# A change to a kernel

A Trainium2 kernel in raw Bass for eight cores. Each change is traced through the code before it is run; then its result is given, and at the end why.

## The inputs

From the reference program:

~~~python
D_MODEL = 1024
BATCH = 1
SEQ = 512
DEPTH = 2
DEC_BATCH = 8
DEC_SEQ = 4
PAST_LEN = 4096
PAGE_SIZE = 128
N_EVEN = (DEPTH + 1) // 2
N_ODD = DEPTH // 2
D_A = D_MODEL // 2
CONV_W = 31
D_B = D_MODEL // 2
POOL_WINDOWS = (2, 4, 8, 16)
N_POOL_GROUPS = len(POOL_WINDOWS)
POOL_G = D_B // N_POOL_GROUPS
MAX_WIN = max(POOL_WINDOWS)
D_C = D_MODEL
H_C = 8
DH_C = D_C // H_C
CHUNK = 128
D_FF = 4 * D_MODEL
N_MOD = 6
EPS = 1e-6
kernel_name = "hybrid_conv_pool_gmlp_decoder_step"
_drawn_inputs = setup_inputs
def setup_inputs(seed: int = 0) -> dict:
    key = jax.random.key(seed)
    ks = iter(jax.random.split(key, 40))
    f32 = jnp.float32
    nrm = lambda shape, s: jax.random.normal(next(ks), shape, f32) * s
    gain = lambda shape: 1.0 + nrm(shape, 0.1)
    return {
        "x_prompt": nrm((BATCH, SEQ, D_MODEL), 1.0),
        "x_sample": nrm((DEC_BATCH, DEC_SEQ, D_MODEL), 1.0),
        "c_prompt": nrm((BATCH, D_MODEL), 1.0),
        "c_sample": nrm((DEC_BATCH, D_MODEL), 1.0),
        "state_conv": nrm((N_EVEN, DEC_BATCH, CONV_W - 1, D_A), 0.5),
        "state_pool": nrm((N_EVEN, DEC_BATCH, MAX_WIN - 1, D_B), 1.0),
        "w_ada": nrm((DEPTH, D_MODEL, N_MOD * D_MODEL), 0.5 * D_MODEL ** -0.5),
        "b_ada": nrm((DEPTH, N_MOD * D_MODEL), 0.1),
        "g_mix": gain((DEPTH, D_MODEL)),
        "g_ffn": gain((DEPTH, D_MODEL)),
        "w_in_ab": nrm((N_EVEN, D_MODEL, 2 * D_A + D_B), D_MODEL ** -0.5),
        "w_dw": nrm((N_EVEN, CONV_W, D_A), CONV_W ** -0.5),
        "b_dw": nrm((N_EVEN, D_A), 0.02),
        "g_conv_ln": gain((N_EVEN, D_A)),
        "b_conv_ln": nrm((N_EVEN, D_A), 0.02),
        "w_pool": nrm((N_EVEN, N_POOL_GROUPS, POOL_G, POOL_G), POOL_G ** -0.5),
        "s_pool": gain((N_EVEN, D_B)),
        "w_out_ab": nrm((N_EVEN, D_A + D_B, D_MODEL), (D_A + D_B) ** -0.5),
        "w_in_c": nrm((N_ODD, D_MODEL, 2 * D_C), D_MODEL ** -0.5),
        "g_v_ln": gain((N_ODD, D_C)),
        "b_v_ln": nrm((N_ODD, D_C), 0.02),
        "w_spatial": nrm((N_ODD, H_C, CHUNK, CHUNK), CHUNK ** -0.5),
        "b_spatial": gain((N_ODD, H_C, CHUNK)),
        "w_out_c": nrm((N_ODD, D_C, D_MODEL), D_C ** -0.5),
        "w_ffn1": nrm((DEPTH, D_MODEL, D_FF), D_MODEL ** -0.5),
        "w_ffn2": nrm((DEPTH, D_FF, D_MODEL), D_FF ** -0.5),
        "g_final": gain((D_MODEL,)),
    }
def setup_inputs(seed=0):
    import zlib
    import numpy as np
    out = dict(_drawn_inputs(seed))
    spreads = {}
    factors = {'b_dw': 8.0, 'g_conv_ln': 3.177, 'b_conv_ln': 23.103, 'b_v_ln': 2.96, 's_pool': 2.822}
    for name, (base, spread) in spreads.items():
        noise = np.random.default_rng([zlib.crc32(name.encode()), seed]).standard_normal(out[name].shape)
        drawn = base * np.exp(spread * noise) if base else spread * noise
        out[name] = __import__('jax').numpy.asarray(drawn.astype(out[name].dtype))
    for name, factor in factors.items():
        out[name] = (out[name] * factor).astype(out[name].dtype)
    return out
~~~

## The kernel

This version passes the check below. Parts that the changes do not touch are left out, as marked.

~~~python
from contextlib import ExitStack
import numpy as np
import concourse.bass as bass
from concourse import mybir
ALU = mybir.AluOpType
ACT = mybir.ActivationFunctionType
F32 = mybir.dt.float32
F32R = mybir.dt.float32r
CORES = 8
P = 128
D = 1024
KT = D // P
SEQ, BATCH_S, SEQ_S = 512, 8, 4
PROMPT_CORES = SEQ // P
ROLES = (0, 4, 1, 5, 2, 6, 3, 7)
CORE_OF = [ROLES.index(role) for role in range(CORES)]
SEQS = BATCH_S // (CORES - PROMPT_CORES)
DA = D // 2
AT = DA // P
TAPS = 31
HIST = TAPS - 1
# ... lines 22 to 27 stand in the diff
EPS = 1e-6
NMOD = 6
SH1, SC1, GT1, SH2, SC2, GT2 = range(NMOD)
KINDS = {SH1: 0, SC1: 1, SH2: 2, SC2: 3}
HALO = 32
SPLIT = 32
CONDS = 32
# ... lines 35 to 37 left out
GROUPS = 4
GW = D // GROUPS
BANK = 512
BLOCK = 2 * D
PITCH = BLOCK + 64
ROWS = 2 * P
RING = 11
AHEAD = 3
HALVES = 4
DVE_TILES = AT - 2
# ... lines 48 to 52 left out
V_BADA = 4 * KT
V_BDW = V_BADA + 2 * len(KINDS) * KT
V_WDW = V_BDW + AT
V_GCLN = V_WDW + TAPS * AT
V_BCLN, V_SPOOL = V_GCLN + AT, V_GCLN + 2 * AT
# ... lines 58 to 61 left out
C_SEL = 0
# ... lines 63 to 67 left out
C_ALL = C_HIST + 2 * P
N_X, N_HALO, N_CONV, N_FFN0, N_ODD, N_V, N_FFN1, N_FINAL = range(8)
class Own:
    def __init__(self, eng, sem):
        self.eng, self.sem, self.n = eng, sem, 0
    def step(self, instruction):
        instruction.then_inc(self.sem, 1)
        self.n += 1
    def after(self):
        self.eng.wait_ge(self.sem, self.n)
def transposed_behind(order):
    return {order.index(("ffn2", layer, q, 0)) - 2: q for layer in (order[0][1],) for q in range(QUARTERS)}
def ffn_order(layer):
    steps = [("ffn1", 0), ("ffn1", 1), ("ffn2", 0), ("ffn1", 2), ("ffn2", 1), ("ffn1", 3), ("ffn2", 2), ("ffn2", 3)]
    return [(name, layer, q, c) for name, q in steps for c in range(4)]
def stream_order():
    def ada(layer, *kinds):
        return [("ada", layer, i, c) for i in kinds for c in range(4)]
# ... lines 86 to 99 stand in the diff
    uses = [(("ada", 0, SC1), "F1"), (("xt", N_X, 0), "T0"), (("xt", N_X, 1), "T1"), (("ada", 0, SH1), "Y"),
            ("halo_t", "F0"),
            ("in_ab", "F0"), ("in_ab_halo", "Y"), ("in_pool", "F1"),
            ("a_t", "T1"), ("a_halo_t", "F0"), ("conv_pe", "F0"), ("pool_d", "F1"),
            ("pool_mix", "Y"), (("ada", 0, SH2), "T1"), ("conv_t", "T0"), (("ada", 0, SC2), "F1"),
            ("conv_n", "F0"), (("ada", 0, GT1), "T1"), ("out_ab", "Y"), (("gate", 0, GT1), "F1"),
            (("ada", 0, GT2), "F0"), (("ada", 1, SH1), "F1"),
            (("xt", N_FFN0, 0), "T0"), (("xt", N_FFN0, 1), "T1"), (("gate", 0, GT2), "Y")]
    def ffn(layer):
        f, t = (lambda q: (("f", layer, q), f"F{q % 2}")), (lambda q: [(("ft", layer, q, b), f"T{b}") for b in range(2)])
        return [f(0), f(1), *t(0), (("ffn", layer), "Y"), f(2), *t(1), f(3), *t(2), *t(3)]
    uses += ffn(0)
    uses += [("g_v", "F1"), (("ada", 1, SC1), "F0"), ("b_v", "F1"), (("xt", N_ODD, 0), "T0"), (("xt", N_ODD, 1), "T1"),
             ("g_final", "Y"), (("ada", 1, GT1), "F1"),
# ... lines 114 to 121 stand in the diff
        count[region] = count.get(region, 0) + 1
    return of
USE_OF = psum_uses()
def last_block(name):
    if name == "out_ab":
        return BLOCK_OF[(name, OUT_AB_ORDER[-1])]
    if name in ("in_ab", "in_v", "in_u", "out_c"):
        return BLOCK_OF[(name, 3)]
    if name == "in_ab_halo":
# ... lines 131 to 136 stand in the diff
        return BLOCK_OF[("ffn1", *name[1:], 3)]
    if name[0] == "ffn":
        return BLOCK_OF[("ffn2", name[1], QUARTERS - 1, 3)]
    return None
def full_counts():
    count, of = {}, {}
    for name, (region, _) in USE_OF.items():
        if last_block(name) is None:
# ... lines 145 to 157 left out
FIRST, SECOND_BANK = slice(0, BANK), slice(BANK, D)
GATED = ("out_ab", ("ffn", 0), "out_c", ("ffn", 1))
XN_OF = {n: i for i, n in enumerate((N_X, N_HALO, N_CONV, N_FFN0, N_ODD, N_FFN1))}
def decoder_step(nc, I, O):
    ctx = ExitStack()
    with ctx:
        def sb(name, shape, dt=F32, where=ctx):
            return where.enter_context(nc.sbuf_tensor(name, shape, dt))
        def sem(name):
            return ctx.enter_context(nc.semaphore(name))
        raw = sb("raw", [P, RING, BLOCK])
# ... lines 169 to 171 left out
        xn = sb("xn", [P, D])
# ... lines 173 to 175 left out
        gates = sb("gates", [P, 2, D])
        gate_rows = sb("gate_rows", [P, 2, GW])
# ... lines 178 to 182 left out
        slot = sb("slot", [P, C_ALL])
        cT = sb("cT", [P, KT, CONDS])
# ... lines 185 to 200 left out
        with ExitStack() as zone:
            r = sb("r", [P, 2, D], where=zone)
            ft_hi = sb("ft_hi", [P, KT, P], F32R, where=zone)
            ft_lo = sb("ft_lo", [P, KT, P], F32R, where=zone)
            u = sb("u", [P, D], where=zone)
            v = sb("v", [P, D], where=zone)
        rows = broad[0:1, :, :]
        conv_n = acc.rearrange("p j c -> p (j c)")
        pool_diag = gates.rearrange("p g (n c) -> p (g n) c", c=P)
        affine, affine_sig = sig.rearrange("p (j t) -> p j t", j=AT), d
        c_rows = early[:, E_C:E_C + 2 * KT].rearrange("p (k v) -> p k v", v=2)
        vec, ident = early[:, E_VEC:E_VEC + V_ALL], early[:, E_IDENT:E_IDENT + P]
        hist_halo = slot[:, C_HIST:C_HIST + 2 * P].rearrange("p (v n) -> p v n", v=2)
        g_v, b_v, g_final = [broad[:, i, :] for i in range(3)]
# ... lines 215 to 220 stand in the diff
        block_used, hi_ready = sem("block_used"), sem("hi_ready")
        lo_ready = sem("lo_ready")
        early_loaded, x_loaded, halo_loaded = sem("early_loaded"), sem("x_loaded"), sem("halo_loaded")
        slot_loaded = sem("slot_loaded")
        rows_loaded, hist_loaded, bias_loaded = sem("rows_loaded"), sem("hist_loaded"), sem("bias_loaded")
        pool_w_loaded, ws_loaded = sem("pool_w_loaded"), sem("ws_loaded")
        const_ready, zeroed, ws_masked = sem("const_ready"), sem("zeroed"), sem("ws_masked")
        dve_step, act_step = sem("dve_step"), sem("act_step")
# ... lines 229 to 234 stand in the diff
        piece_made, piece_hi, piece_lo = sem("piece_made"), sem("piece_hi"), sem("piece_lo")
        sig_ready, tok_ready, a_ready, conv_step = sem("sig_ready"), sem("tok_ready"), sem("a_ready"), sem("conv_step")
        diag_ready, diag_used = sem("diag_ready"), sem("diag_used")
        pool_diag_ready, pool_diag_used = sem("pool_diag_ready"), sem("pool_diag_used")
        d_ready, affine_ready = sem("d_ready"), sem("affine_ready")
        relu_ready, square_ready = sem("relu_ready"), sem("square_ready")
        u_ready, v_ready, y_ready = sem("u_ready"), sem("v_ready"), sem("y_ready")
        out_ready = [sem(f"out_ready{b}") for b in range(2)]
        y_stored, state_stored, v_stored = sem("y_stored"), sem("state_stored"), sem("v_stored")
        def at(name):
            return region[USE_OF[name][0]]
        def full(eng, name):
            n = last_block(name)
            if n is None:
                eng.wait_ge(psum_full[USE_OF[name][0]], FULL_OF[name])
            else:
                eng.wait_ge(block_used, n + 1)
        def raw_landed(eng, n):
            eng.wait_ge(raw_full[n % RING], 16 * (n // RING + 1))
        def parts_ready(eng, s, half):
            eng.wait_ge(lo_ready, 2 * s + half + 1)
        def freed(name):
            return psum_free[USE_OF[name][0]]
        def wide(ap):
            return ap.rearrange("p b n -> p (b n)")
        block = ctx.enter_context(nc.Block())
        @block.sync
        def _(sp):
            def slot_free(n):
                before = n - RING
                if before < 0:
                    return
                if ORDER[before] in SPLIT_OF and ORDER[before][0] not in ("in_ab", "in_pool"):
                    parts_ready(sp, SPLIT_OF[ORDER[before]], 1)
                else:
                    sp.wait_ge(block_used, before + 1)
            def stream(lo, hi):
                for n in range(lo, hi):
                    slot_free(n)
                    sp.dma_start(raw[:, n % RING, :], I["stream"][n, :, 0:BLOCK]).then_inc(raw_full[n % RING], 16)
            sp.dma_start(early[:, :], I["early"]).then_inc(early_loaded, 16)
            stream(0, 1)
            sp.dma_start(x[:, :], I["x"]).then_inc(x_loaded, 16)
            stream(1, 2)
            sp.dma_start(x_halo[:, :], I["x_halo"]).then_inc(halo_loaded, 16)
            stream(2, RING)
            sp.dma_start(slot[:, :], I["slot"]).then_inc(slot_loaded, 16)
            sp.wait_ge(zeroed, 2)
            sp.dma_start(hist[0:LOADED, :], I["hist"]).then_inc(hist_loaded, 16)
            stream(RING, RING + 3)
            for g in range(GROUPS):
                sp.dma_start(gate_bias[32 * g:32 * g + 2, :, :], I["gate_bias"][g]).then_inc(bias_loaded, 16)
            sp.dma_start(w_pool[:, :, :], I["w_pool"]).then_inc(pool_w_loaded, 16)
# ... lines 288 to 298 stand in the diff
        @block.gpsimd
        def _(pool):
            g = nc.gpsimd
            g.memset(cT[:, :, :], 0.0).then_inc(const_ready, 1)
            g.memset(eps[:, :], EPS).then_inc(const_ready, 1)
            g.memset(ones[:, :], 1.0).then_inc(const_ready, 1)
            g.memset(hist[:, :], 0.0).then_inc(zeroed, 1)
# ... lines 306 to 314 left out
            g.dma_start(O["state"][0:LOADED, :], hist[0:LOADED, :]).then_inc(state_stored, 16)
            g.dma_start(O["state"][LOADED:LOADED + TAIL, :], hist[P - TAIL:P, :]).then_inc(state_stored, 16)
            g.dma_start(O["state_halo"], hist_halo[:, :, :]).then_inc(state_stored, 16)
# ... lines 318 to 321 left out
            g.dma_start(O["v"], v[0:LOADED, :]).then_inc(v_stored, 16)
        @block.tensor
        def _(pe):
            def take(name):
                r_name, n = USE_OF[name]
                if n:
                    pe.wait_ge(psum_free[r_name], n)
                return region[r_name]
            def give(name, mm):
                mm.then_inc(psum_full[USE_OF[name][0]], 1)
            def piece_ready(name):
                pe.wait_ge(piece_lo, PIECE_OF[name] + 1)
            def transposes(name, src, rows_in):
                out = take(name)
                for i, ap in enumerate(src):
                    mm = nc.tensor.transpose(out[0:ap.shape[1], 0, i * rows_in:(i + 1) * rows_in], ap,
# ... lines 338 to 343 left out
            def broadcast(name, i):
                out = take(name)
                for b in range(2):
                    mm = nc.tensor.matmul(out[:, b, :], ones[:, :], rows[:, i, b * BANK:(b + 1) * BANK], start=True, stop=True)
                give(name, mm)
            def ada(layer, i, lo=0, hi=4):
                out = take(("ada", layer, i)) if lo == 0 else at(("ada", layer, i))
                for c in range(lo, hi):
                    n = BLOCK_OF[("ada", layer, i, c)]
                    raw_landed(pe, n)
                    for kk in range(2):
                        k = 2 * c + kk
# ... lines 356 to 362 stand in the diff
                out = take(("gate", layer, i))
                pe.wait_ge(gate_rows_ready, n + 1)
                for grp in (0, 2, 1, 3):
                    if grp == 1:
                        pe.wait_ge(gate_half, n + 1)
                    part = slice(32 * grp, 32 * grp + 32)
                    mm = nc.tensor.matmul(out[:, grp // 2, grp % 2 * GW:(grp % 2 + 1) * GW], slot[part, C_SEL:C_SEL + P],
                                          gate_rows[part, n % 2, :], start=True, stop=True, skip_group_check=True)
# ... lines 371 to 376 stand in the diff
                for half in range(2):
                    parts_ready(pe, s, half)
                    n = (2 * s + half) % HALVES
                    w = (w_hi[:, n, :], w_lo[:, n, :])
                    for piece in range(2):
                        b, kk = (half, piece) if by_bank else (piece, half) if banks == 2 else (0, 2 * half + piece)
                        for i, (a, c) in enumerate(((0, 0), (0, 1), (1, 0))):
                            mm = nc.tensor.matmul(out[:, b, :], act[a][:, k0 + kk, :], w[c][:, piece * BANK:(piece + 1) * BANK],
                                                  start=(first and kk == 0 and i == 0),
                                                  stop=(last and kk == 4 // banks - 1 and i == 2), skip_group_check=True)
                    if half == 0:
                        mm.then_inc(half_used, 1)
                    elif signal:
                        mm.then_inc(block_used, 1)
            def halo_product(name, out, k0, parts, first, last):
# ... lines 392 to 394 left out
                for kk in range(kts):
                    for grp in range(GROUPS):
                        mm = nc.tensor.matmul(out[32 * grp:32 * grp + 32, 0:parts * P], h_halo[:, k0 + kk, :], w[:, kk, grp],
                                              start=(first and kk == 0), stop=(last and kk == kts - 1), skip_group_check=True)
                mm.then_inc(block_used, 1)
# ... lines 400 to 405 left out
            def ffn(layer, norm):
# ... lines 407 to 457 left out
            def convolve(lo, hi):
                for tap in range(lo, hi):
                    first = HALO - HIST + tap
                    for bank, tile, matrix, n, ready, used in (
# ... lines 462 to 464 left out
                        mm = nc.tensor.matmul(conv[:, bank, 0:P], matrix[:, tap % n, :], a_ext[:, tile, first:first + P],
                                              start=(tap == 0), stop=(tap == TAPS - 1), skip_group_check=True)
                        if tap < TAPS - 1:
                            mm.then_inc(used, 1)
# ... lines 469 to 474 left out
            for i in range(AT):
                cols = slice(DA + i * P, DA + (i + 1) * P)
                nc.tensor.matmul(out[:, 0, i * P:(i + 1) * P], hist[:, cols], slot[:, C_BAND + i * P:C_BAND + (i + 1) * P],
                                 start=True, stop=False, skip_group_check=True)
                mm = nc.tensor.matmul(out[:, 0, i * P:i * P + REACH], hist_halo[:, 1, :],
                                      slot[:, C_BAND_HALO + i * REACH:C_BAND_HALO + (i + 1) * REACH], start=False, stop=True,
                                      skip_group_check=True)
# ... lines 482 to 486 left out
            for i in range(AT):
                mm = nc.tensor.matmul(out[:, 0, i * P:(i + 1) * P], w_pool[:, i, :], d[:, i, :], start=True, stop=True,
                                      skip_group_check=True)
# ... lines 490 to 498 left out
            for bank in range(2):
                for j in range(AT):
                    mm = nc.tensor.transpose(out_n[:, bank, j * P:(j + 1) * P], conv_n[:, j * P:(j + 1) * P], ident)
# ... lines 502 to 535 left out
            for i in range(HEADS):
                mm = nc.tensor.matmul(out[:, i // 4, i % 4 * P:(i % 4 + 1) * P], ws_t[:, i, :], v[:, i * P:(i + 1) * P],
                                      start=True, stop=True, skip_group_check=True)
            give("spatial", mm)
            gate(1, GT1, 2)
            ada(1, SH2, 0, 3)
            pe.wait_ge(y_ready, 1)
            for b in range(2):
                transposes(("yt", b), [u[:, k * P:(k + 1) * P] for k in range(4 * b, 4 * b + 4)], P)
            ada(1, SH2, 3, 4)
            piece_ready(("yt", 1))
            projection("out_c", (h_hi, h_lo))
# ... lines 548 to 556 stand in the diff
            sc = nc.scalar
            def half_hi(name, half):
                n, s = BLOCK_OF[name], SPLIT_OF[name]
                if s >= 2 and half == 0:
                    act.wait_ge(half_used, s - 1)
                elif s >= 2:
                    act.wait_ge(block_used, SPLITS[s - 2] + 1)
                raw_landed(act, n)
                sc.activation(w_hi[:, (2 * s + half) % HALVES, :], raw[:, n % RING, half * D:(half + 1) * D], ACT.Copy)\
# ... lines 566 to 575 left out
            def std(norm):
                rows_in = HALO if norm == N_HALO else P
                act.wait_ge(var_ready, STD_OF[norm] + 1)
                sc.activation(stat[0:rows_in, norm, 15:16], stat[0:rows_in, norm, 14:15], ACT.Sqrt,
                              bias=eps[0:rows_in, :]).then_inc(std_ready, 1)
# ... lines 581 to 586 left out
            def made_hi(dst, src, name):
                if name in MADE_OF:
                    act.wait_ge(piece_made, MADE_OF[name] + 1)
                sc.activation(dst, src, ACT.Copy).then_inc(piece_hi, 1)
            def norm_pieces_hi(layer, norm, sh, sc_):
# ... lines 592 to 595 left out
                for k in range(4, KT):
                    for c, (lo, hi) in enumerate(((0, SPLIT), (SPLIT, P))):
                        own.step(sc.activation(h[:, k, lo:hi], at(name)[:, 0, k % 4 * P + lo:k % 4 * P + hi], ACT.Identity,
                                               bias=shift[:, k, c:c + 1], scale=scale[:, k, c:c + 1]))
# ... lines 600 to 608 left out
            def copy_out(dst, name, signal=None):
                full(act, name)
                sc.activation(dst, wide(at(name)), ACT.Copy).then_inc(freed(name), 1)
            def ffn_hi(layer, lo, hi):
                for name in ffn_order(layer)[lo:hi]:
                    weights_hi(name)
            def diagonals(lo, hi):
                for tap in range(lo, hi):
# ... lines 617 to 619 left out
                    sc.activation(diag[:, tap % ACT_DIAGS, :], ident, ACT.Copy, scale=vec[:, w:w + 1]).then_inc(diag_ready, 1)
            def ffn(layer):
                order = ffn_order(layer)
                behind = transposed_behind(order)
                for n in range(len(order)):
# ... lines 625 to 628 left out
                    if name == "ffn1" and c == 3:
                        f = ("f", layer, q)
                        full(act, f)
                        if layer or q >= 2:
                            before = (layer, q - 2) if q >= 2 else (layer - 1, q + 2)
                            act.wait_ge(psum_full["T1"], FULL_OF[("ft", *before, 1)])
                        elif q == 0:
                            act.wait_ge(state_stored, 16 * 3)
                        sc.activation(r[:, q % 2, :], wide(at(f)), ACT.Relu).then_inc(relu_ready, 1)
                        act.wait_ge(relu_ready, layer * QUARTERS + q + 1)
                        act.sem_inc(freed(f), 1)
                        sc.activation(r[:, q % 2, :], r[:, q % 2, :], ACT.Square).then_inc(square_ready, 1)
# ... lines 641 to 643 left out
            sc.activation(c_sig[:, :, :], c_rows[:, :, :], ACT.Sigmoid).then_inc(c_sigmoid, 1)
# ... lines 645 to 655 left out
            sc.activation(sig[:, :], at("in_ab")[:, 1, :], ACT.Sigmoid).then_inc(sig_ready, 1)
            sc.activation(sig_halo[:, :], at("in_ab_halo")[:, 0, P:2 * P], ACT.Sigmoid).then_inc(sig_ready, 1)
# ... lines 658 to 663 left out
            sc.activation(a_ext[:, :, 0:HALO], at("a_halo_t")[:, 0, 0:AT * HALO].rearrange("p (j t) -> p j t", j=AT),
                          ACT.Copy).then_inc(a_ready, 1)
# ... lines 666 to 670 left out
            sc.activation(d[:, :, :], at("pool_d")[:, 0, :].rearrange("p (j t) -> p j t", j=AT), ACT.Copy).then_inc(d_ready, 1)
# ... lines 672 to 688 left out
            for j in range(AT):
                sc.activation(affine_sig[:, j, :], at("conv_n")[:, 0, j * P:(j + 1) * P], ACT.Sigmoid,
                              bias=vec[:, V_BCLN + j:V_BCLN + j + 1], scale=vec[:, V_GCLN + j:V_GCLN + j + 1])\
# ... lines 692 to 708 left out
            copy_out(g_final, "g_final")
            four_hi("in_v")
            four_hi("in_u")
            std(N_V)
            full(act, "in_u")
            sc.activation(u[:, :], wide(at("in_u")), ACT.Copy).then_inc(u_ready, 1)
            act.wait_ge(u_ready, 1)
            act.sem_inc(freed("in_u"), 1)
            copy_out(gates[:, 0, :], ("gate", 1, GT1))
            psum_pieces_hi(h_hi, [("yt", 0), ("yt", 1)])
# ... lines 719 to 728 stand in the diff
                cols = slice(b * BANK, (b + 1) * BANK)
                own.step(sc.activation(xn[:, cols], x[:, cols], ACT.Square, scale=D ** -0.5, accum_out=squares[b]))
                own.after()
                if b == 0:
                    own.step(sc.activation(with_eps, squares[0], ACT.Identity, bias=eps[:, :]))
            own.after()
            sc.activation(stat[:, N_FINAL, 15:16], squares[1], ACT.Sqrt, bias=with_eps).then_inc(added_ready, 1)
# ... lines 736 to 741 stand in the diff
            dv = nc.vector
            def half_lo(name, half):
                n, s = BLOCK_OF[name], SPLIT_OF[name]
                dve.wait_ge(hi_ready, 2 * s + half + 1)
                buf = (2 * s + half) % HALVES
                dv.tensor_tensor(w_lo[:, buf, :], raw[:, n % RING, half * D:(half + 1) * D],
                                 w_hi[:, buf, :].bitcast(F32), ALU.subtract).then_inc(lo_ready, 1)
            def weights_lo(name):
                for half in range(2):
                    half_lo(name, half)
# ... lines 752 to 762 left out
            def mean_square(norm, rows_in=P):
                joined(norm, 2, rows_in)
                mean, var, out = [stat[0:rows_in, norm, i:i + 1] for i in (12, 13, 14)]
                dv.scalar_tensor_tensor(out, mean, mean, var, ALU.mult, ALU.add).then_inc(var_ready, 1)
            def variance(norm, halves):
                moments(norm, halves)
                joined(norm, len(halves))
                dv.tensor_copy(stat[:, norm, 14:15], stat[:, norm, 13:14]).then_inc(var_ready, 1)
# ... lines 771 to 778 left out
            def normalise(norm, dst, src, rows_in=P):
                dv.tensor_scalar(dst, src, inverse_root(norm, rows_in), None, ALU.mult).then_inc(xn_ready, 1)
            def modulation(layer, i):
                name, kind = ("ada", layer, i), KINDS[i]
                full(dve, name)
                own.after()
                dv.transpose(mod_t.rearrange("p k c -> p (k c)"), at(name)[:, 0, 0:GW]).then_inc(freed(name), 1)
                dve.wait_ge(freed(name), USE_OF[name][1] + 1)
                dst = mod[:, layer, kind]
                bias = vec[:, V_BADA + (layer * len(KINDS) + kind) * KT:][:, 0:KT].unsqueeze(2).broadcast_to([P, KT, 2])
# ... lines 789 to 794 left out
            def gate(layer, i, n):
                name = ("ada", layer, i)
                full(dve, name)
                dv.tensor_tensor(gate_rows[:, n % 2, :], at(name)[:, 0, 0:GW], gate_bias[:, n, :], ALU.add)\
                  .then_inc(gate_rows_ready, 1)
                dve.wait_ge(gate_rows_ready, n + 1)
                dve.sem_inc(freed(name), 1)
# ... lines 802 to 818 left out
            def piece(dst_lo, src, dst_hi, name):
                dve.wait_ge(piece_hi, PIECE_OF[name] + 1)
                return dv.tensor_tensor(dst_lo, src, dst_hi.bitcast(F32), ALU.subtract).then_inc(piece_lo, 1)
            def norm_pieces_lo(norm):
                for b in range(2):
                    k = slice(4 * b, 4 * b + 4)
                    piece(h_lo[:, k, :], h[:, k, :], h_hi[:, k, :], (norm, b))
            def psum_pieces_lo(lo, hi, names):
                for b, name in enumerate(names):
                    k = slice(4 * b, 4 * b + 4)
                    piece(lo[:, k, :].rearrange("p k t -> p (k t)"), at(name)[:, 0, :],
                          hi[:, k, :].rearrange("p k t -> p (k t)"), name)
                    dve.wait_ge(piece_lo, PIECE_OF[name] + 1)
                    dve.sem_inc(freed(name), 1)
# ... lines 833 to 839 stand in the diff
                    out = wide(at(name))
                    own.step(dv.tensor_tensor(xn[:, cols], out[:, cols], gates[:, n % 2, cols], ALU.mult))
                product(FIRST)
                own.after()
                add(FIRST)
                full(dve, name)
                product(SECOND_BANK)
# ... lines 847 to 852 stand in the diff
            def ffn(layer):
                order = ffn_order(layer)
                behind = transposed_behind(order)
                for n in range(len(order)):
                    if n in behind:
                        q = behind[n]
                        lo, hi = (h_lo, h_hi) if q == QUARTERS - 1 else (ft_lo, ft_hi)
                        psum_pieces_lo(lo, hi, [("ft", layer, q, b) for b in range(2)])
                    if n + AHEAD < len(order):
                        weights_lo(order[n + AHEAD])
# ... lines 863 to 866 left out
            dv.tensor_tensor(cT[:, :, 0:2], c_rows[:, :, :], c_sig[:, :, :], ALU.mult).then_inc(c_silu, 1)
# ... lines 868 to 891 left out
            dv.tensor_tensor(h_halo[:, :, :], at("halo_t")[:, 0, 0:KT * HALO].rearrange("p (k t) -> p k t", k=KT), scale,
                             ALU.mult).then_inc(freed("halo_t"), 1)
            modulation(0, SH1)
            own.after()
            for b in range(2):
                ks = slice(4 * b, 4 * b + 4)
                for c, lo, hi in sides:
                    late = mod[:, 0, KINDS[SH1], ks, c:c + 1].broadcast_to([P, 4, hi - lo])
# ... lines 900 to 903 left out
            dv.tensor_tensor(h_halo[:, :, :], h_halo[:, :, :], shift, ALU.add).then_inc(halo_made, 1)
# ... lines 905 to 915 left out
            for i, (past, _, mask, sigmoid, name, cols) in enumerate(parts):
                dve.wait_ge(sig_ready, i + 1)
                dv.tensor_tensor(sigmoid[:, :], at(name)[:, 0, 0:cols], sigmoid[:, :], ALU.mult).then_inc(freed(name), 1)
                dve.wait_ge(freed(name), USE_OF[name][1] + 1)
                dv.scalar_tensor_tensor(past, sigmoid[:, :], mask, past, ALU.mult, ALU.add).then_inc(tok_ready, 1)
            half_lo(("in_pool", 1), 1)
            def convolve(lo, hi):
                for tap in range(lo, hi):
                    for j in range(DVE_TILES):
                        n = tap * DVE_TILES + j
                        src = a_ext[:, j, HALO - HIST + tap:HALO - HIST + tap + P]
# ... lines 927 to 938 left out
            for i, (_, past, mask, _, _, cols) in enumerate(parts):
                dv.scalar_tensor_tensor(past, at("in_pool")[:, i, 0:cols], mask, past, ALU.mult, ALU.add).then_inc(tok_ready, 1)
# ... lines 941 to 946 left out
            bias = vec[:, V_BDW + DVE_TILES:V_BDW + AT].unsqueeze(2).broadcast_to([P, AT - DVE_TILES, P])
            dv.tensor_tensor(acc[:, DVE_TILES:, :], at("conv_pe")[:, :, 0:P], bias, ALU.add).then_inc(conv_step, 1)
# ... lines 949 to 953 left out
            dv.tensor_scalar(conv_n[:, :], at("conv_t")[:, 0, :], stat[:, N_CONV, 12:13], inverse_root(N_CONV),
                             ALU.subtract, ALU.mult).then_inc(xn_ready, 1)
# ... lines 956 to 959 left out
            for j in range(AT):
                gain, bias = vec[:, V_GCLN + j:V_GCLN + j + 1], vec[:, V_BCLN + j:V_BCLN + j + 1]
# ... lines 962 to 965 left out
            dv.tensor_tensor(h[:, 0:AT, :], affine[:, :, :], affine_sig[:, :, :], ALU.mult).then_inc(piece_made, 1)
# ... lines 967 to 970 left out
            dve.wait_ge(bias_loaded, 16 * GROUPS)
# ... lines 972 to 996 left out
            dv.tensor_tensor(v[:, :], v[:, :], b_v, ALU.add).then_inc(v_ready, 1)
            full(dve, "spatial")
            dve.wait_ge(u_ready, 1)
            for i in range(HEADS):
                cols = slice(i * P, (i + 1) * P)
                own.step(dv.scalar_tensor_tensor(u[:, cols], at("spatial")[:, i // 4, i % 4 * P:(i % 4 + 1) * P],
                                                 slot[:, C_BS + i:C_BS + i + 1], u[:, cols], ALU.add, ALU.mult))
            own.after()
# ... lines 1005 to 1007 left out
            four_lo("out_c")
            modulation(1, SH2)
            gated_add("out_c", 2)
            normalise(N_FFN1, xn[:, :], x[:, :])
            modulation(1, SC2)
            modulated(1, N_FFN1, SH2, SC2)
            norm_pieces_lo(N_FFN1)
# ... lines 1015 to 1021 stand in the diff
            rstd = inverse_root(N_FINAL)
            dve.sem_inc(rstd_ready, 1)
            dv.scalar_tensor_tensor(xn[:, FIRST], x[:, FIRST], rstd, g_final[:, FIRST], ALU.mult, ALU.mult)\
              .then_inc(out_ready[0], 1)
def build_program():
    nc = bass.Bass("TRN2", target_bir_lowering=False)
    ins = {"stream": [len(ORDER), P, PITCH], "early": [P, E_ALL], "x": [P, D], "x_halo": [HALO, D], "slot": [P, C_ALL],
           "rows": [1, 3, D], "hist": [LOADED, D],
           "gate_bias": [GROUPS, 2, 4, GW], "w_pool": [P, AT, P], "ws_t": [P, HEADS, P]}
    outs = {"y": [P, D], "state": [LOADED + TAIL, D], "state_halo": [P, 2, P], "v": [LOADED, D]}
    I = {n: nc.dram_tensor(f"in_{n}", s, F32, kind="ExternalInput").ap() for n, s in ins.items()}
# ... lines 1033 to 1043 stand in the diff
        b = w["w_in_ab"][0][ROWS * c:ROWS * (c + 1), 0:D]
    elif kind == "in_pool":
        return w["w_in_ab"][0][4 * P * c:4 * P * (c + 1), D:].reshape(4, P, DA).transpose(1, 0, 2).reshape(P, BLOCK)
    elif kind == "in_v":
        b = w["w_in_c"][0][ROWS * c:ROWS * (c + 1), D:]
    elif kind == "in_u":
        b = w["w_in_c"][0][ROWS * c:ROWS * (c + 1), 0:D]
    elif kind == "ffn1":
        _, layer, q, _ = name
        b = w["w_ffn1"][layer][ROWS * c:ROWS * (c + 1), q * D:(q + 1) * D]
    elif kind == "ffn2":
        _, layer, q, _ = name
# ... lines 1056 to 1085 left out
def kernel(**inputs):
    from concourse.bass_utils import run_bass_kernel_spmd
    w = {n: np.asarray(a) for n, a in inputs.items()}
    f32 = np.float32
    stream = np.zeros((len(ORDER), P, PITCH), f32)
    for n, name in enumerate(ORDER):
        stream[n, :, 0:BLOCK] = weight_block(w, name)
    b_ada = w["b_ada"].reshape(2, NMOD, D)
    vec = np.ascontiguousarray(np.concatenate(
        [by_channel(w["g_mix"]), by_channel(w["g_ffn"]),
# ... lines 1096 to 1102 stand in the diff
    b_spatial = w["b_spatial"][0].T
    maps = []
    for core in ROLES:
        x, x_halo = np.zeros((P, D), f32), np.zeros((HALO, D), f32)
        hist, hist_halo = np.zeros((LOADED, D), f32), np.zeros((HALO, D), f32)
        slot = slot_constants(core)
        if core < PROMPT_CORES:
# ... lines 1110 to 1112 left out
            c_rows = np.repeat(w["c_prompt"], 2, axis=0)
# ... lines 1114 to 1143 left out
        for at in (0, SECOND):
# ... lines 1145 to 1151 left out
~~~

## The check

Each version is built for the chip and then run in the instruction-level simulator with its race detector on. The run must end, and the outputs must be finite and agree with the reference within bounds. A version can fail by a data race, a semaphore race, a deadlock, NaN or inf, wrong values, a read of memory that it has not written, or a refusal by the build. The simulator fills memory that was never written with NaN and refuses most reads of bytes that still belong to an earlier tile.

## Change 1, to the kernel above

~~~diff
--- before.py
+++ after.py
@@ -22,6 +22,7 @@
 PHIST = 15
 WINDOWS = (2, 4, 8, 16)
 REACH = max(WINDOWS)
+LATE = 3
 FF = 4 * D
 QUARTERS = FF // D
 HEADS = 8
@@ -86,14 +87,15 @@
     def four(name):
         return [(name, c) for c in range(4)]
     gate0, gate1, shift1, ffn0 = ada(0, GT1), ada(1, GT1), ada(1, SH1), ffn_order(0)
+    late = [("late", c) for c in range(LATE)]
     out_ab = [("out_ab", c) for c in OUT_AB_ORDER]
     return [*ada(0, SC1, SH1), *four("in_ab"), ("in_pool", 0), ("in_pool", 1), *ada(0, SH2, SC2), *gate0[:1],
             *out_ab[:2], *gate0[1:], *out_ab[2:], *ada(0, GT2), *shift1[:2], *ffn0[:2], *shift1[2:], *ffn0[2:],
             *ada(1, SC1), *gate1[:2], *four("in_v")[:2], *gate1[2:], *four("in_v")[2:], *four("in_u"), *ada(1, SH2),
-            *four("out_c"), *ada(1, SC2), *ada(1, GT2), *ffn_order(1)]
+            *four("out_c"), *ada(1, SC2), *ada(1, GT2)[:1], *ffn_order(1), *late]
 ORDER = stream_order()
 BLOCK_OF = {name: n for n, name in enumerate(ORDER)}
-SPLITS = [n for n, name in enumerate(ORDER) if name[0] != "ada"]
+SPLITS = [n for n, name in enumerate(ORDER) if name[0] not in ("ada", "late")]
 SPLIT_OF = {ORDER[n]: s for s, n in enumerate(SPLITS)}
 BY_BANK = (("out_ab", OUT_AB_ORDER[-1]), ("out_c", 3), *[("ffn2", layer, QUARTERS - 1, 3) for layer in range(2)])
 def psum_uses():
@@ -114,8 +116,9 @@
              ("in_v", "F0"), ("in_u", "F1"), ("spatial", "F0"), (("gate", 1, GT1), "Y"), (("ada", 1, SH2), "F1"),
              (("yt", 0), "T0"), (("yt", 1), "T1"), ("out_c", "Y"),
              (("ada", 1, SC2), "F0"), (("xt", N_FFN1, 0), "T0"), (("xt", N_FFN1, 1), "T1"),
-             (("ada", 1, GT2), "F1"), (("gate", 1, GT2), "Y")]
+             (("ada", 1, GT2), "F1")]
     uses += ffn(1)
+    uses += [("late", "F0"), ("late_gate", "F1"), ("late_gate_2", "T0"), ("late_gate_3", "T1")]
     count, of = {}, {}
     for name, region in uses:
         of[name] = (region, count.get(region, 0))
@@ -131,6 +134,8 @@
         return BLOCK_OF[("in_ab", 3)]
     if name == "in_pool":
         return BLOCK_OF[("in_pool", 1)]
+    if name == ("ada", 1, GT2):
+        return BLOCK_OF[(*name, 0)]
     if name[0] == "ada":
         return BLOCK_OF[(*name, 3)]
     if name[0] == "f":
@@ -215,6 +220,7 @@
         psum = ctx.enter_context(nc.psum_tensor("psum", [P, 8, BANK], F32))
         region = {"F0": psum[:, 0:2, :], "F1": psum[:, 2:4, :], "T0": psum[:, 4:5, :], "T1": psum[:, 5:6, :],
                   "Y": psum[:, 6:8, :]}
+        late_gates = psum[:, 2:6, :]
         raw_full = [sem(f"raw_full{i}") for i in range(RING)]
         psum_full = {n: sem(f"psum_full_{n}") for n in region}
         psum_free = {n: sem(f"psum_free_{n}") for n in region}
@@ -229,6 +235,8 @@
         c_sigmoid, c_silu = sem("c_sigmoid"), sem("c_silu")
         var_ready, std_ready, xn_ready = sem("var_ready"), sem("std_ready"), sem("xn_ready")
         gate_rows_ready, gate_half = sem("gate_rows_ready"), sem("gate_half")
+        late_full, late_rows, late_gate = sem("late_full"), sem("late_rows"), sem("late_gate")
+        late_second, sum_copied = sem("late_second"), sem("sum_copied")
         halo_made, half_used, x_added, mod_ready = sem("halo_made"), sem("half_used"), sem("x_added"), sem("mod_ready")
         scaled = sem("scaled")
         added_ready, rstd_ready = sem("added_ready"), sem("rstd_ready")
@@ -288,11 +296,14 @@
             sp.dma_start(rows[:, :, :], I["rows"]).then_inc(rows_loaded, 16)
             stream(RING + 3, 2 * RING)
             sp.dma_start(ws_t[:, :, :], I["ws_t"]).then_inc(ws_loaded, 16)
-            stream(2 * RING, len(ORDER))
-            for b in range(2):
-                sp.wait_ge(out_ready[b], 1)
-                cols = slice(b * BANK, (b + 1) * BANK)
-                sp.dma_start(O["y"][:, cols], xn[:, cols]).then_inc(y_stored, 16)
+            stream(2 * RING, len(ORDER) - 1)
+            n = len(ORDER) - 1
+            slot_free(n)
+            for half, landed in enumerate((raw_full[n % RING], late_second)):
+                cols = slice(half * D, (half + 1) * D)
+                sp.dma_start(raw[:, n % RING, cols], I["stream"][n, :, cols]).then_inc(landed, 16)
+            sp.wait_ge(out_ready[0], 1)
+            sp.dma_start(O["y"][:, FIRST], xn[:, FIRST]).then_inc(y_stored, 16)
             sp.wait_ge(y_stored, 16 * 2)
             sp.wait_ge(state_stored, 16 * 3)
             sp.wait_ge(v_stored, 16)
@@ -356,7 +367,7 @@
                         for grp in range(GROUPS):
                             src = kk * D + grp * GW
                             mm = nc.tensor.matmul(out[32 * grp:32 * grp + 32, 0, 0:GW], cT[:, k, :],
-                                                  raw[:, n % RING, src:src + GW], start=(k == 0), stop=(k == KT - 1),
+                                                  raw[:, n % RING, src:src + GW], start=(k == 0), stop=(k == KT - 1 or (layer, i, k) == (1, GT2, 1)),
                                                   skip_group_check=True)
                     mm.then_inc(block_used, 1)
             def gate(layer, i, n):
@@ -371,6 +382,46 @@
                     if grp == 2:
                         mm.then_inc(gate_half, 1)
                 give(("gate", layer, i), mm)
+            def late_ada():
+                out = take("late")
+                for name in ("late_gate", "late_gate_2", "late_gate_3"):
+                    take(name)
+                def rows(n, k, half, src, width, first=False):
+                    for grp in range(GROUPS):
+                        at_ = src + grp * width
+                        mm = nc.tensor.matmul(out[32 * grp:32 * grp + 32, half, 0:P], cT[:, k, :],
+                                              raw[:, n % RING, at_:at_ + P], start=first, stop=(k == KT - 1),
+                                              skip_group_check=True)
+                    return mm
+                def spread(half):
+                    pe.wait_ge(late_rows, half + 1)
+                    for grp in range(GROUPS):
+                        part = slice(32 * grp, 32 * grp + 32)
+                        mm = nc.tensor.matmul(late_gates[:, grp, half * P:(half + 1) * P], slot[part, C_SEL:C_SEL + P],
+                                              gate_rows[part, 1, half * P:(half + 1) * P], start=True, stop=True,
+                                              skip_group_check=True)
+                    mm.then_inc(late_gate, 1)
+                n = BLOCK_OF[("late", 0)]
+                raw_landed(pe, n)
+                for kk in range(2):
+                    for half in range(2):
+                        mm = rows(n, 2 + kk, half, kk * D + half * P, GW, kk == 0)
+                mm.then_inc(block_used, 1)
+                n = BLOCK_OF[("late", 1)]
+                raw_landed(pe, n)
+                for kk in range(4):
+                    mm = rows(n, 4 + kk, 0, kk * BANK, P)
+                mm.then_inc(late_full, 1)
+                n = BLOCK_OF[("late", 2)]
+                raw_landed(pe, n)
+                for kk in range(2):
+                    rows(n, 4 + kk, 1, kk * BANK, P)
+                spread(0)
+                pe.wait_ge(late_second, 16)
+                for kk in range(2, 4):
+                    mm = rows(n, 4 + kk, 1, kk * BANK, P)
+                mm.then_inc(late_full, 1)
+                spread(1)
             def product(name, out, k0, act, first, last, signal=True):
                 s, by_bank = SPLIT_OF[name], name in BY_BANK
                 banks = out.shape[1]
@@ -548,9 +599,8 @@
             ada(1, SC2)
             ada(1, GT2, 0, 1)
             norm_transposes(N_FFN1, xn)
-            ada(1, GT2, 1, 4)
-            gate(1, GT2, 3)
             ffn(1, N_FFN1)
+            late_ada()
         @block.scalar
         def _(act):
             own = Own(act, act_step)
@@ -719,10 +769,13 @@
             four_hi("out_c")
             added_std(2, N_FFN1)
             norm_pieces_hi(1, N_FFN1, SH2, SC2)
-            ffn_hi(1, 0, 1)
-            copy_out(gates[:, 1, :], ("gate", 1, GT2))
-            ffn_hi(1, 1, AHEAD)
+            ffn_hi(1, 0, AHEAD)
             ffn(1)
+            sum_ = wide(at(("ffn", 1)))
+            act.wait_ge(half_used, SPLIT_OF[ORDER[last_block(("ffn", 1))]] + 1)
+            sc.activation(xn[:, FIRST], sum_[:, FIRST], ACT.Copy).then_inc(sum_copied, 1)
+            full(act, ("ffn", 1))
+            sc.activation(xn[:, SECOND_BANK], sum_[:, SECOND_BANK], ACT.Copy).then_inc(sum_copied, 1)
             squares, with_eps = [stat[:, N_FINAL, i:i + 1] for i in (14, 17)], stat[:, N_FINAL, 18:19]
             for b in range(2):
                 act.wait_ge(x_added, 2 * len(GATED) - 1 + b)
@@ -736,6 +789,8 @@
             act.wait_ge(rstd_ready, 1)
             act.wait_ge(scaled, 1)
             sc.activation(xn[:, SECOND_BANK], u[:, SECOND_BANK], ACT.Copy, scale=stat[:, N_FINAL, 16:17]).then_inc(out_ready[1], 1)
+            act.wait_ge(out_ready[1], 1)
+            act.dma_start(O["y"][:, SECOND_BANK], xn[:, SECOND_BANK]).then_inc(y_stored, 16)
         @block.vector
         def _(dve):
             own = Own(dve, dve_step)
@@ -833,7 +888,7 @@
             def add(cols):
                 dv.tensor_tensor(x[:, cols], x[:, cols], xn[:, cols], ALU.add).then_inc(x_added, 1)
             def gated_add(name, n):
-                gate_name = (("gate", 0, GT1), ("gate", 0, GT2), ("gate", 1, GT1), ("gate", 1, GT2))[n]
+                gate_name = (("gate", 0, GT1), ("gate", 0, GT2), ("gate", 1, GT1))[n]
                 dve.wait_ge(freed(gate_name), USE_OF[gate_name][1] + 1)
                 dve.wait_ge(half_used, SPLIT_OF[ORDER[last_block(name)]] + 1)
                 def product(cols):
@@ -847,6 +902,25 @@
                 own.after()
                 add(SECOND_BANK)
                 dve.sem_inc(freed(name), 1)
+            def late_gated_add():
+                def rows(half):
+                    cols = slice(half * P, (half + 1) * P)
+                    dve.wait_ge(late_full, half + 1)
+                    dv.tensor_tensor(gate_rows[:, 1, cols], at("late")[:, half, 0:P], gate_rows[:, 1, cols], ALU.add)\
+                      .then_inc(late_rows, 1)
+                def product(half, cols):
+                    dve.wait_ge(sum_copied, half + 1)
+                    dve.wait_ge(late_gate, half + 1)
+                    own.step(dv.tensor_tensor(xn[:, cols].rearrange("p (g n) -> p g n", g=GROUPS),
+                                              late_gates[:, :, half * P:(half + 1) * P],
+                                              xn[:, cols].rearrange("p (g n) -> p g n", g=GROUPS), ALU.mult))
+                    own.after()
+                rows(0)
+                product(0, FIRST)
+                rows(1)
+                add(FIRST)
+                product(1, SECOND_BANK)
+                add(SECOND_BANK)
             def ffn_lo(layer, lo, hi):
                 for name in ffn_order(layer)[lo:hi]:
                     weights_lo(name)
@@ -1015,7 +1089,7 @@
             gate(1, GT2, 3)
             ffn_lo(1, 0, AHEAD)
             ffn(1)
-            gated_add(("ffn", 1), 3)
+            late_gated_add()
             dve.wait_ge(x_added, 2 * len(GATED))
             dve.wait_ge(v_stored, 16)
             dv.tensor_tensor(u[:, SECOND_BANK], x[:, SECOND_BANK], g_final[:, SECOND_BANK], ALU.mult).then_inc(scaled, 1)
@@ -1033,11 +1107,21 @@
     O = {n: nc.dram_tensor(f"out_{n}", s, F32, kind="ExternalOutput").ap() for n, s in outs.items()}
     decoder_step(nc, I, O)
     return nc
+def halves_by_group(a):
+    return a.reshape(*a.shape[:-1], 2, GROUPS, P).swapaxes(-3, -2).reshape(*a.shape[:-1], D)
 def weight_block(w, name):
     kind, c = name[0], name[-1]
+    if kind == "late" and c:
+        b = w["w_ada"][1][D // 2:, GT2 * D:(GT2 + 1) * D][:, (c - 1) * BANK:c * BANK]
+        return b.reshape(4, P, BANK).transpose(1, 0, 2).reshape(P, BLOCK)
+    if kind == "late":
+        b = halves_by_group(w["w_ada"][1][ROWS:2 * ROWS, GT2 * D:(GT2 + 1) * D])
+        return b.reshape(2, P, D).transpose(1, 0, 2).reshape(P, BLOCK)
     if kind == "ada":
         _, layer, i, _ = name
         b = w["w_ada"][layer][ROWS * c:ROWS * (c + 1), i * D:(i + 1) * D]
+        if (layer, i) == (1, GT2):
+            b = halves_by_group(b)
         if i in KINDS:
             b = b.reshape(ROWS, KT, GROUPS, 32).transpose(0, 2, 1, 3).reshape(ROWS, D)
     elif kind == "in_ab":
@@ -1096,7 +1180,7 @@
          *[by_channel(b_ada[layer, i]) for layer in range(2) for i in KINDS],
          *[by_channel(w[n][0]) for n in ("b_dw", "w_dw", "g_conv_ln", "b_conv_ln", "s_pool")]], axis=1))
     rows = np.ascontiguousarray(np.stack([w["g_v_ln"][0], w["b_v_ln"][0], w["g_final"]]).reshape(1, 3, D))
-    bias = np.stack([b_ada[layer, i] for layer in range(2) for i in (GT1, GT2)]).reshape(4, GROUPS, GW)
+    bias = np.stack([*b_ada[0, [GT1, GT2]], b_ada[1, GT1], halves_by_group(b_ada[1, GT2])]).reshape(4, GROUPS, GW)
     gate_bias = np.ascontiguousarray(np.repeat(bias.transpose(1, 0, 2)[:, None], 2, axis=1))
     w_pool = np.ascontiguousarray(w["w_pool"][0].transpose(1, 0, 2))
     spatial = w["w_spatial"][0].transpose(2, 0, 1)
~~~

### Trace

1. The hunks in order.
 - LATE = 3. ORDER keeps one ("ada",1,GT2) block and appends three "late" blocks, which SPLITS excludes.
 - psum_uses drops ("gate",1,GT2) from Y and adds "late" on F0, "late_gate" on F1, "late_gate_2" on T0 and "late_gate_3" on T1. last_block gets a case for ("ada",1,GT2).
 - late_gates is banks 2 to 5. Five semaphores are new.
 - SP splits the last load in two and stores only the first half of y.
 - PE gets a stop flag at k=1 and late_ada, and loses gate(1,GT2,3).
 - ACT copies Y to xn, stores the second half of y, and loses copy_out of gates[:,1].
 - DVE gets late_gated_add.
 - The host side permutes columns.

2. Block numbers. ada SC1,SH1 take 0-7, in_ab 8-11, in_pool 12-13, SH2,SC2 14-21, and GT1 with out_ab 22-29. GT2 takes 4, SH1 4 and ffn0 32, which reaches 70. SC1 ends at 74, GT1 and in_v at 82, in_u at 86, SH2 at 90, out_c at 94 and SC2 at 98. ("ada",1,GT2,0) is 98, ffn order(1) is 99-130, and late is 131, 132, 133. The length is 134.
 PE runs ada(1,SC2), ada(1,GT2,0,1), ffn, late_ada, so block_used rises in ORDER's order. DVE's full(("ada",1,GT2)) waits for 99, which that single ada block supplies.

3. Ring slots. For n=131, 132 and 133, `before` is 120, 121 and 122, all ffn blocks in SPLIT_OF, so parts_ready is the wait. lo_ready follows DVE's read of raw, which itself waits hi_ready, so both readers are done. No load reuses a late slot, so the missing block_used increments of 132 and 133 are never awaited.
 The last load: 133%11=1. raw_full[1] has had n=1,12,...,122, twelve loads or 192; the first half brings 208, and raw_landed asks 16*(12+1)=208. The second half uses late_second, awaited at 16 before kk=2,3. Each semaphore has one load behind its final 16.

4. Does the dropped Y use unbalance a count? Y now goes out_c, then ("ffn",1). out_c is freed by gated_add's `dve.sem_inc(freed(name), 1)`, and the removed gate took its copy_out increment with it. Nothing takes Y after ("ffn",1), so the absent free there is harmless. FULL_OF for the late names counts gives that never occur, but DVE waits on late_full instead, and these names come last in each region. The body of full_counts is partly left out.

5. Startup of ffn(1). ACT's third block in ffn_hi(1,0,3) needs block 99 used. PE needs norm pieces and DVE's parts 99 for that. DVE makes the norm pieces before gate(1,GT2,3) and reaches the parts of 99 after it; that gate's wait of 99 is met before norm_transposes. No cycle forms.

6. Taking PSUM. take("late") waits for F0's free after f(1,2); ACT supplies it after relu_ready. late_gate waits for f(1,3) and the T takes wait for DVE's sem_inc after piece_lo. All four takes precede the first late matmul, so banks 0 to 5 are idle.

7. Accumulation. Block 131: kk=0 with half 0 starts bank 0 on four quadrants, then half 1 starts bank 1; kk=1 adds k=3. Block 132 adds k=4..7 to bank 0. Block 133 adds k=4,5, then 6,7, to bank 1. Each start clears one bank × quadrant, and no other group is open there. k=0,1 are in gate_rows through gate(1,GT2,3), which adds the bias. The k ranges 0-1, 2-3 and 4-7 cover all eight once.

8. Columns. halves_by_group puts original column h*512+g*128+p at g*256+h*128+p. Block 131 reads kk*D+half*128+grp*256, which is that place. Blocks 132 and 133 read kk*512+grp*128 from columns (c-1)*512 onward, so half=c-1. Bias row 3 is permuted the same way. late_gates[:,grp,half*P:] then holds columns half*512+grp*128, and the product views xn[:,cols] as (g n) with n=128. The values line up, and shapes are [P,4,128] throughout.

9. Row tiles in spread. The four matmuls have K=32 on different row groups, where the Trainium skill's PSUM page says that different row tiles must not write one bank at once. Here grp goes to bank 2+grp, so each has its own bank, which is why no gate_half wait is needed. Matmuls around them write bank 1 with K=128. The increment on the last matmul is sound, since the TensorE page states in-order completion.

10. Can spread(1) write banks 2-5 while DVE reads them in product(0)? spread(1) waits late_rows>=2. DVE issues rows(0), then product(0) ending in own.after(), then rows(1), which gives the second increment. The read is complete by then. product(1) waits late_gate>=2, so it follows the write. start=True in spread(1) clears bits only; half 0's data stays, and was already consumed.
 rows(0) reads bank 0 while PE works on bank 1. rows(1) reads bank 1 after late_full 2, with no PE write left there.

11. gate_rows: spread(0) reads columns 0:128 of index 1 while rows(1) writes 128:256, disjoint bytes. rows(0) follows the awaited gate_rows_ready. One operand is PSUM and one SBUF, both fp32, which is legal. The product likewise has one PSUM input.

12. Copies of Y. ACT waits half_used for the last split. BY_BANK includes ("ffn2",1,3,3), so bank 6 is complete and PE is on bank 7; the second copy waits block_used 131. Is xn free? PE's transposes of xn precede those matmuls in PE order, and DVE's earlier xn write preceded the transposes. DVE's in-place product waits sum_copied half+1.
 ACT then overwrites xn FIRST with Square after x_added 7, which follows add(FIRST)'s read, and SECOND after 8. The total of x_added is 6+2=8, matching both waits.

13. Progress at the tail. PE reaches late_full 1 alone; DVE rows(0) lets spread(0) pass; product(0) needs sum_copied 1, from ACT after ffn. rows(1) needs late_full 2, which needs only late_second. No engine waits on a later step of itself.

14. Output. ACT waits out_ready[1] and stores columns 512:1024; SP stores 0:512 after out_ready[0]. The columns are disjoint. y_stored is awaited at 32, which only both complete stores give, so sharing it is harmless. A DMA from ACT is legal HWDGE.

15. Names: the inner `rows` and `product` are local to the new functions, so `broadcast` still sees the SBUF rows. gates[:,1] loses its last writer, and its last reader goes too, since gated_add with n=3 is gone.

16. Weighing. No fault was found. The riskiest new access is PE's second write to banks 2-5 beside DVE's read of their first columns, closed by own.after() inside product before rows(1) increments late_rows. What remains is the unprinted part of full_counts and the zone layout. The forecast is a pass.

Verdict before the run: it passes the check (chance of passing: 88 in 100).

### Result

The version passed the check. It also gave the right result on a Trainium2 chip.

## Why change 1 passed

A near version failed with a data race:

~~~text
PsumBankConflict: PSUM bank conflict (core 0): PE WRITE(psum) and the earlier PE WRITE(psum) both use PSUM bank 2, partitions 0-31, and nothing orders them: the earlier instruction is PE instruction #1726 and engine PE is only synchronized with PE instructions through #1717. PSUM collision: two Tensor Engine matmuls from different row tiles (stationary operands at SBUF partitions 0 and 32, tiling mode 32x128) write the same PSUM bank quadrant (partitions 0-127 and 0-127) without ordering. The PE array runs different row tiles of one tiling mode concurrently; on trn2 this is NRT error 1004 (PSUM_COLLISION) at 4 or more fp32 columns per matmul and silently wrong sums at 1-2 columns.
[cut]
~~~

From that version to this one:

~~~diff
--- before.py
+++ after.py
@@ -119,5 +119,5 @@
              (("ada", 1, GT2), "F1")]
     uses += ffn(1)
-    uses += [("late", "F0"), ("late_gate", "F1")]
+    uses += [("late", "F0"), ("late_gate", "F1"), ("late_gate_2", "T0"), ("late_gate_3", "T1")]
     count, of = {}, {}
     for name, region in uses:
@@ -221,4 +221,5 @@
         region = {"F0": psum[:, 0:2, :], "F1": psum[:, 2:4, :], "T0": psum[:, 4:5, :], "T1": psum[:, 5:6, :],
                   "Y": psum[:, 6:8, :]}
+        late_gates = psum[:, 2:6, :]
         raw_full = [sem(f"raw_full{i}") for i in range(RING)]
         psum_full = {n: sem(f"psum_full_{n}") for n in region}
@@ -383,5 +384,7 @@
                 give(("gate", layer, i), mm)
             def late_ada():
-                out, out_gate = take("late"), take("late_gate")
+                out = take("late")
+                for name in ("late_gate", "late_gate_2", "late_gate_3"):
+                    take(name)
                 def rows(n, k, half, src, width, first=False):
                     for grp in range(GROUPS):
@@ -395,5 +398,5 @@
                     for grp in range(GROUPS):
                         part = slice(32 * grp, 32 * grp + 32)
-                        mm = nc.tensor.matmul(out_gate[:, half, grp * P:(grp + 1) * P], slot[part, C_SEL:C_SEL + P],
+                        mm = nc.tensor.matmul(late_gates[:, grp, half * P:(half + 1) * P], slot[part, C_SEL:C_SEL + P],
                                               gate_rows[part, 1, half * P:(half + 1) * P], start=True, stop=True,
                                               skip_group_check=True)
@@ -901,5 +904,4 @@
                 dve.sem_inc(freed(name), 1)
             def late_gated_add():
-                gate_ = wide(at("late_gate"))
                 def rows(half):
                     cols = slice(half * P, (half + 1) * P)
@@ -910,5 +912,7 @@
                     dve.wait_ge(sum_copied, half + 1)
                     dve.wait_ge(late_gate, half + 1)
-                    own.step(dv.tensor_tensor(xn[:, cols], gate_[:, cols], xn[:, cols], ALU.mult))
+                    own.step(dv.tensor_tensor(xn[:, cols].rearrange("p (g n) -> p g n", g=GROUPS),
+                                              late_gates[:, :, half * P:(half + 1) * P],
+                                              xn[:, cols].rearrange("p (g n) -> p g n", g=GROUPS), ALU.mult))
                     own.after()
                 rows(0)
~~~

Most fragile is `spread`. Its four matmuls use stationary slices `slot[part, ...]` at partitions 0, 32, 64 and 96, so K=32 each and four different row tiles, with no wait between them.

The PSUM page and the message give the same deciding rule. Different row tiles of one tiling mode may not write one bank quadrant unordered, and PE queue order does not count as ordering.

In the near version `out_gate[:, half, grp * P:(grp + 1) * P]` sent all four to one bank. F1 starts at bank 2, so for `half` 0 that is the bank in the message. Stationary partitions 0 and 32 are `grp` 0 and 1 of `spread(0)`. Disjoint columns did not help.

Here `late_gates[:, grp, half * P:(half + 1) * P]` over `psum[:, 2:6, :]` gives banks 2, 3, 4 and 5, one per row tile. `spread(1)` returns to each bank with the same row tile. Taking `late_gate_2` and `late_gate_3` as well waits until T0 and T1 are free.

The surviving `gate` does put two row tiles in one bank. Its order `(0, 2, 1, 3)` and `pe.wait_ge(gate_half, n + 1)` protect it.

DVE's read of these banks is kept apart from `spread(1)` by PE's wait for `late_rows` 2, whose second increment is on `rows(1)`, behind that read on DVE.

The trace in hindsight. The forecast was right. Step 9 decided it: it cited the row-tile rule and placed each `grp` in bank 2+grp. Step 10 closed the DVE read against `spread(1)`. Two side remarks are loose, without changing the outcome. Step 11 has `rows(1)` write while `spread(0)` reads, but `product(0)` waits `late_gate` 1 before `rows(1)` is issued, so `spread(0)` has finished. Step 13 says that `late_full` 2 needs only `late_second`, but in PE order it also stands behind the landing of block 133's first half and the `late_rows` wait of `spread(0)`, which `rows(0)` meets. The recount agrees on 134 blocks, on slot 1 with 12 earlier loads (192, then 208), and on `x_added` 6+2=8. Step 4 touched the left-out body of `full_counts`. The pass settles that doubt and the zone layout of step 16 for the simulator, and the result reports a right answer on the chip too.

To carry over. When matmuls with K=32 operands at different start partitions are added, write down the PSUM bank of each. Two row tiles of one tiling mode in one bank quadrant need a wait or an explicit drain between them even when their columns are disjoint.
